# Gated convolution, gated linear attention, then banded attention with pooling, in blocks

A Trainium2 kernel in Tile, and a series of changes to it. Each change is traced through the code, then its result is given.

The sequence is cut into four blocks, and `ORDER` lists the eight stages of every block in the order in which they are traced. Each `project` call takes weights and activations split into a high and a low F32R part, and TensorE adds the partial products in a PSUM tile of pool `pm`, while ScalarE, VectorE and GpSimd do the splitting, the activations and the elementwise part of the norms. Activations travel between stages as pairs in the 32 "x" slots or as tiles in the 24 "f" slots, handed on through `keep`; the residual streams, the `z` tiles from A1z to A1n and C1's carries between blocks go through DRAM tiles, while `halo` and `state` carry over in SBUF. Dependencies between accesses of one tile order the engines, and a tile waits for a slot of its tag until an earlier tile's last access is done.

## The inputs

The reference program's inputs, by name, type and shape:

~~~text
x: float32 [1, 2048, 1024]
meta: float32 [16, 1024]
conv_w_in: float32 [1, 1024, 3072]
conv_b_in: float32 [1, 3072]
conv_w_dw: float32 [1, 31, 1024]
conv_b_dw: float32 [1, 1024]
conv_norm_g: float32 [1, 1024]
conv_norm_b: float32 [1, 1024]
conv_w_out: float32 [1, 1024, 1024]
conv_b_out: float32 [1, 1024]
gla_w_in: float32 [1, 1024, 3088]
gla_w_a2: float32 [1, 16, 512]
gla_b_a: float32 [1, 512]
gla_norm_g: float32 [1, 256]
gla_w_out: float32 [1, 1024, 1024]
post_ln_g: float32 [2, 1024]
post_ln_b: float32 [2, 1024]
pre_norm_g_2: float32 [1, 1024]
w_in_2: float32 [1, 1024, 2304]
rel_bias_2: float32 [32, 8]
attn_sink_2: float32 [1, 8]
pool_w_2: float32 [1, 4, 128, 128]
pool_scale_2: float32 [1, 512]
w_out_2: float32 [1, 1024, 1024]
post_norm_g_2: float32 [1, 1024]
~~~

## The kernel

This version passes the check below.

~~~python
from contextlib import ExitStack
import concourse.bass as bass
import concourse.tile as tile
from concourse import mybir
from concourse._compat import with_exitstack
from concourse.masks import make_identity
F32 = mybir.dt.float32
F32R = mybir.dt.float32r
U8 = mybir.dt.uint8
AF = mybir.ActivationFunctionType
ALU = mybir.AluOpType
AX = mybir.AxisListType
PSUM = bass.MemoryType.PSUM
DRAM = bass.MemoryType.DRAM
P = 128
D = 1024
KT = D // P
META = 16
SEQ = 2048
T = META + SEQ
NB = 4
BT = SEQ // NB
FW = BT + META
TAPS = 31
HALO = TAPS - 1
ALPHA = 4.0 ** 0.25
LN_EPS = 1e-5
RMS_EPS = 1e-6
GH = 4
GV = 256
CB = 128
NC = BT // CB
SUB = 32
WINDOWS = (2, 4, 8, 16)
QH = 8
KEYS = 384
NEG = -1e30
V_BIN, V_BDW, V_NG, V_NB, V_BOUT = 0, 24, 32, 40, 48
V_LG0, V_LB0, V_LG1, V_LB1 = 56, 64, 72, 80
V_BA, V_GN, V_PRE, V_PSC, V_POST = 88, 92, 94, 102, 106
NV = 114
@with_exitstack
def tile_block_pair(
    ctx: ExitStack,
    tc: tile.TileContext,
    xT: bass.AP,
    vecs: bass.AP,
    wdw: bass.AP,
    sink: bass.AP,
    relb: bass.AP,
    onehot: bass.AP,
    outband: bass.AP,
    icnt: bass.AP,
    pool_w: bass.AP,
    w_a2: bass.AP,
    w_a1: bass.AP,
    wA1: bass.AP,
    wA2: bass.AP,
    wB1: bass.AP,
    wB2: bass.AP,
    wC1: bass.AP,
    wC2: bass.AP,
    outT: bass.AP,
):
    nc = tc.nc
    def pool(name, bufs, space=None):
        kw = {} if space is None else {"space": space}
        return ctx.enter_context(tc.tile_pool(name=name, bufs=bufs, **kw))
    cp = pool("const", 1)
    wp = pool("w", 3)
    xp = pool("x", 32)
    fp = pool("f", 24)
    tp = pool("t", TBUFS)
    iop = pool("io", 4)
    sm = pool("sm", 2)
    gp = pool("g", 1)
    dp = pool("d", 1, DRAM)
    pm = pool("pm", 2, PSUM)
    pst = pool("pst", 2, PSUM)
    pa = pool("pa", 2, PSUM)
    po = pool("po", 1, PSUM)
    def fslice(name):
        return fp.tile([P, FS], F32, tag="f", name=name)
    def tslice(name):
        return tp.tile([P, FW], F32, tag="t", name=name)
    def iot(name):
        return iop.tile([P, FW], F32, tag="io", name=name)
    def vcol(base, i):
        return vec[:, base + i:base + i + 1]
    def splits(n):
        return [(0, n)] if n <= 512 else [(0, 272), (272, 256)]
    def cols(n):
        return [(j * P, min(P, n - j * P)) for j in range((n + P - 1) // P)]
    def weights(src, parts=2):
        out = []
        for i in range(parts):
            part = src[:, i * KT // parts:(i + 1) * KT // parts, :]
            shape = list(part.shape)
            raw = wp.tile(shape, F32, tag="raw", name="raw")
            nc.sync.dma_start(raw, part)
            hi = wp.tile(shape, F32R, tag="whi", name="whi", bufs=5)
            nc.scalar.copy(hi, raw)
            lo = wp.tile(shape, F32R, tag="wlo", name="wlo", bufs=5)
            nc.gpsimd.tensor_tensor(lo, raw, hi.bitcast(F32), ALU.subtract)
            out.append((hi, lo))
        return out
    def vweights(src):
        out = []
        for i in range(4):
            part = src[i // 2].rearrange("p k m -> p (k m)").rearrange("p (k m) -> p k m", m=GV)[:, 2 * (i % 2):2 * (i % 2) + 2, :]
            raw = wp.tile([P, KT // 2, P], F32, tag="raw", name="raw")
            hi = wp.tile([P, KT // 2, P], F32R, tag="whi", name="whi", bufs=5)
            lo = wp.tile([P, KT // 2, P], F32R, tag="wlo", name="wlo", bufs=5)
            raw, hi, lo = (t.rearrange("p k m -> p (k m)").rearrange("p (k m) -> p k m", m=GV) for t in (raw, hi, lo))
            nc.sync.dma_start(raw, part)
            nc.scalar.copy(hi, raw)
            nc.gpsimd.tensor_tensor(lo, raw, hi.bitcast(F32), ALU.subtract)
            out.append((hi, lo))
        return out
    def product(src, x, outs):
        for i, (hi, lo) in enumerate(weights(src)):
            nk = KT // 2
            for ps, c0, cn in outs:
                for k in range(nk):
                    xh, xl = x[nk * i + k]
                    nc.tensor.matmul(ps, hi[:, k, :], xh[:, c0:c0 + cn], start=(i == 0 and k == 0), stop=False)
                    nc.tensor.matmul(ps, hi[:, k, :], xl[:, c0:c0 + cn], start=False, stop=False)
                for k in range(nk):
                    nc.tensor.matmul(ps, lo[:, k, :], x[nk * i + k][0][:, c0:c0 + cn], start=False,
                                     stop=(i == 1 and k == nk - 1))
    def project(src, x, n, name, o=0):
        outs = []
        for c0, cn in splits(n):
            ps = pm.tile([P, 512], F32, tag="mm", name=name)
            outs.append((ps[:, :cn], o + c0, cn))
        product(src, x, outs)
        return [(ps, c0 - o, cn) for ps, c0, cn in outs]
    def pair(name):
        return (xp.tile([P, FW], F32R, tag="x", name=name + "h"), xp.tile([P, FW], F32R, tag="x", name=name + "l"))
    def split_pair(pr, f, n):
        nc.scalar.copy(pr[0][:, :n], f[:, :n])
        nc.vector.tensor_tensor(pr[1][:, :n], f[:, :n], pr[0][:, :n].bitcast(F32), ALU.subtract)
    def rstd_bcast(ssum, c0, cn, scale, eps):
        st = pst.tile([P, NC, P], F32, tag="st", name="st")
        rs = gp.tile([P, 8], F32, tag="rs", name="rs", bufs=2)
        cc = cols(cn)
        nf = sum(1 for _, m in cc if m == P)
        for j, (o, m) in enumerate(cc):
            nc.tensor.transpose(st[:m, j, :], ssum[:, c0 + o:c0 + o + m], ident)
        for m, a, b in ((P, 0, nf),) + (((cc[-1][1], nf, nf + 1),) if nf < len(cc) else ()):
            nc.vector.reduce_sum(rs[:m, a:b], st[:m, a:b, :], axis=AX.X)
            nc.vector.tensor_scalar(rs[:m, a:b], rs[:m, a:b], scale, eps, ALU.mult, ALU.add)
            nc.gpsimd.tensor_tensor(rs[:m, a:b], rs[:m, a:b], mhalf[:m, a:b], ALU.pow)
        rb = pst.tile([P, 512], F32, tag="st", name="rb")
        for j, (o, m) in enumerate(cc):
            nc.tensor.transpose(rb[:, o:o + m], rs[:m, j:j + 1].to_broadcast([m, P]), ident[:m, :m])
        return rb
    def mean_bcast(msum, c0, cn):
        mb = pst.tile([P, 512], F32, tag="st", name="mb")
        nc.tensor.matmul(mb[:, :cn], omean, msum[:, c0:c0 + cn], start=True, stop=True)
        return mb
    def total(f, n):
        acc = sm.tile([P, FW], F32, tag="sum", name="msum")
        nc.vector.tensor_tensor(acc[:, :n], f[0][:, :n], f[1][:, :n], ALU.add)
        for k in range(2, KT):
            nc.vector.tensor_tensor(acc[:, :n], acc[:, :n], f[k][:, :n], ALU.add)
        return acc
    def squares(f, n):
        acc = sm.tile([P, FW], F32, tag="sum", name="ssum")
        nc.scalar.activation(acc[:, :n], f[0][:, :n], AF.Square)
        for k in range(1, KT):
            sq = tslice("sq")
            nc.scalar.activation(sq[:, :n], f[k][:, :n], AF.Square)
            nc.vector.tensor_tensor(acc[:, :n], acc[:, :n], sq[:, :n], ALU.add)
        return acc
    def center(f, msum, n, bcol=None):
        for c0, cn in splits(n):
            mb = mean_bcast(msum, c0, cn)
            for k in range(KT):
                v = f[k][:, c0:c0 + cn]
                if bcol is None:
                    nc.vector.tensor_tensor(v, v, mb[:, :cn], ALU.subtract)
                else:
                    nc.vector.scalar_tensor_tensor(v, v, bcol[:, k:k + 1], mb[:, :cn], ALU.add, ALU.subtract)
    vec = cp.tile([P, NV], F32, name="vec")
    nc.sync.dma_start(vec, vecs)
    dw = cp.tile([P, KT, TAPS], F32, name="dw")
    nc.sync.dma_start(dw, wdw)
    ident = cp.tile([P, P], F32, name="ident")
    make_identity(nc, ident)
    omean = cp.tile([P, P], F32, name="omean")
    nc.vector.memset(omean, 1.0 / D)
    mhalf = cp.tile([P, 8], F32, name="mhalf")
    nc.vector.memset(mhalf, -0.5)
    halo = cp.tile([P, KT, HALO], F32, name="halo")
    nc.vector.memset(halo, 0.0)
    state = cp.tile([P, GH, GV], F32, name="state")
    wa1 = cp.tile([P, KT, 32], F32, name="wa1")
    nc.sync.dma_start(wa1, w_a1)
    ict = cp.tile([P, 4, 16], F32, name="ict")
    nc.sync.dma_start(ict, icnt)
    nsink = cp.tile([P, QH], F32, name="nsink")
    snk = cp.tile([P, QH], F32, name="snk")
    nc.sync.dma_start(snk, sink[0:1, :].to_broadcast([P, QH]))
    nc.vector.tensor_scalar(nsink, snk, -1.0, None, ALU.mult)
    bsum = cp.tile([P, 1], F32, name="bsum")
    nc.vector.reduce_sum(bsum, vec[:, V_BOUT:V_BOUT + 8], axis=AX.X)
    bps = pst.tile([P, 512], F32, tag="st", name="bps")
    nc.tensor.matmul(bps[:, 0:1], omean, bsum, start=True, stop=True)
    bcen = cp.tile([P, KT], F32, name="bcen")
    nc.vector.tensor_scalar(bcen, vec[:, V_BOUT:V_BOUT + 8], bps[:, 0:1], 1.0 / ALPHA, ALU.subtract, ALU.mult)
    LEVELS = (1, 2, 4, 8, 16)
    lm = cp.tile([P, len(LEVELS), NC, SUB // 2], U8, name="lm")
    eye = cp.tile([P, SUB], F32, name="eye")
    blkm = cp.tile([P, P // SUB], F32, name="blkm")
    mt = cp.tile([P, P], F32, name="mt")
    nc.gpsimd.memset(mt[:, 0:4], 1.0)
    nc.gpsimd.affine_select(mt[:, 0:4], mt[:, 0:4], pattern=[[-SUB, 4]], compare_op=ALU.is_ge, fill=0.0, base=0,
                            channel_multiplier=1)
    nc.gpsimd.affine_select(blkm, mt[:, 0:4], pattern=[[SUB, 4]], compare_op=ALU.is_ge, fill=0.0, base=SUB - 1,
                            channel_multiplier=-1)
    nc.vector.reduce_sum(eye, ident.rearrange("p (i j) -> p j i", j=SUB), axis=AX.X)
    for li, b in enumerate(LEVELS):
        v = mt[:, 0:64].rearrange("p (i j) -> p i j", j=b)
        nc.gpsimd.memset(mt[:, 0:64], 1.0)
        nc.gpsimd.affine_select(v, v, pattern=[[-2 * b, 64 // b], [0, b]], compare_op=ALU.is_ge, fill=0.0,
                                base=0, channel_multiplier=1)
        nc.gpsimd.affine_select(v, v, pattern=[[2 * b, 64 // b], [0, b]], compare_op=ALU.is_ge, fill=0.0,
                                base=b - 1, channel_multiplier=-1)
        nc.vector.reduce_sum(mt[:, 64:80], mt[:, 0:64].rearrange("p (i j) -> p j i", j=16), axis=AX.X)
        for c in range(NC):
            nc.vector.tensor_copy(lm[:, li, c, :], mt[:, 64:80])
    rb_sb = cp.tile([32, QH], F32, name="rb_sb")
    nc.sync.dma_start(rb_sb, relb)
    oh = fslice("oh")[:32, :512]
    nc.sync.dma_start(oh, onehot)
    ob = fslice("ob")[:, :512]
    nc.sync.dma_start(ob, outband[0:1, :].to_broadcast([P, 512]))
    bdram = dp.tile([QH, P, 512], F32, name="bdram")
    for h in range(QH):
        rps = pst.tile([P, 512], F32, tag="st", name="rps")
        nc.tensor.matmul(rps, rb_sb[:, h:h + 1].to_broadcast([32, P]), oh, start=True, stop=True)
        rsb = iot("rsb")[:, :512]
        nc.vector.tensor_tensor(rsb, rps, ob, ALU.add)
        nc.sync.dma_start(bdram[h], rsb)
    def load_bias(dst, h):
        src = bdram[h]
        nc.sync.dma_start(dst, bass.AP(src.tensor, src.offset + 127, [[511, P], [1, KEYS]]))
    h1d = dp.tile([P, KT, T], F32, name="h1d")
    h2d = dp.tile([P, KT, SEQ], F32, name="h2d")
    blk = [(0, FW)] + [(META + BT * b, BT) for b in range(1, NB)]
    keep = {}
    def A1(b):
        t0, n = blk[b]
        x = []
        for k in range(KT):
            f = iot("h0")
            nc.sync.dma_start(f[:, :n], xT[:, k, t0:t0 + n])
            pr = pair("h0")
            split_pair(pr, f, n)
            x.append(pr)
        c = []
        for k in range(KT):
            glu = fslice("glu")
            nc.gpsimd.tensor_copy(glu[:, 0:HALO], halo[:, k, :])
            sg = tslice("sg")
            for ps, c0, cn in project(wA1[KT + k], x, n, "pg"):
                nc.scalar.activation(sg[:, c0:c0 + cn], ps, AF.Sigmoid, bias=vcol(V_BIN, KT + k))
            for ps, c0, cn in project(wA1[k], x, n, "pq"):
                nc.vector.scalar_tensor_tensor(glu[:, HALO + c0:HALO + c0 + cn], ps, vcol(V_BIN, k),
                                               sg[:, c0:c0 + cn], ALU.add, ALU.mult)
            nc.gpsimd.tensor_copy(halo[:, k, :], glu[:, n:n + HALO])
            now = tc.cur_priority
            tc.cur_priority = now + CONV_LATER
            acc = sm.tile([P, FW], F32, tag="acc", name="acc")
            nc.vector.tensor_scalar(acc[:, :n], glu[:, 1:1 + n], dw[:, k, 1:2], vcol(V_BDW, k), ALU.mult, ALU.add)
            for j in range(2, TAPS):
                nc.vector.scalar_tensor_tensor(acc[:, :n], glu[:, j:j + n], dw[:, k, j:j + 1], acc[:, :n],
                                               ALU.mult, ALU.add)
            nc.vector.scalar_tensor_tensor(glu[:, :n], glu[:, :n], dw[:, k, 0:1], acc[:, :n], ALU.mult, ALU.add)
            tc.cur_priority = now + 50
            c.append(glu)
        keep["A1", b] = x, c
    def A1z(b):
        t0, n = blk[b]
        x, c = keep.pop(("A1", b))
        zd = dp.tile([P, KT, FW], F32, name=f"zd{b}")
        for k in range(KT):
            z = iot("z")
            for ps, c0, cn in project(wA1[2 * KT + k], x, n, "pz"):
                nc.scalar.activation(z[:, c0:c0 + cn], ps, AF.Silu, bias=vcol(V_BIN, 2 * KT + k))
            nc.sync.dma_start(zd[:, k, :n], z[:, :n])
        keep["conv", b] = c, zd
    def A1n(b):
        t0, n = blk[b]
        c, zd = keep.pop(("conv", b))
        center(c, total(c, n), n)
        ssum = squares(c, n)
        for c0, cn in splits(n):
            rb = rstd_bcast(ssum, c0, cn, 1.0 / D, LN_EPS)
            for k in range(KT):
                v = c[k][:, c0:c0 + cn]
                nc.vector.tensor_tensor(v, v, rb[:, :cn], ALU.mult)
        for k in range(KT):
            z = iot("zl")
            nc.sync.dma_start(z[:, :n], zd[:, k, :n])
            v = c[k][:, :n]
            nc.scalar.activation(v, v, AF.Silu, bias=vcol(V_NB, k), scale=vcol(V_NG, k))
            nc.vector.tensor_tensor(v, v, z[:, :n], ALU.mult)
        keep["g", b] = c
    def pairs(f, n, name):
        x = []
        for v in f:
            pr = pair(name)
            split_pair(pr, v, n)
            x.append(pr)
        return x
    def residual_norm(x, wsrc, res, n, bcol, g, bb, dst):
        f = []
        for m in range(KT):
            r = iot("res")
            nc.sync.dma_start(r[:, :n], res[:, m, :])
            v = fslice("hf")
            for ps, c0, cn in project(wsrc[m], x, n, "py"):
                nc.vector.scalar_tensor_tensor(v[:, c0:c0 + cn], ps, 1.0 / ALPHA, r[:, c0:c0 + cn],
                                               ALU.mult, ALU.add)
            f.append(v)
        center(f, total(f, n), n, bcol)
        ssum = squares(f, n)
        for c0, cn in splits(n):
            rb = rstd_bcast(ssum, c0, cn, 1.0 / D, LN_EPS / (ALPHA * ALPHA))
            for k in range(KT):
                v = f[k][:, c0:c0 + cn]
                nc.vector.tensor_tensor(v, v, rb[:, :cn], ALU.mult)
        for k in range(KT):
            v = f[k][:, :n]
            nc.scalar.activation(v, v, AF.Identity, bias=vcol(bb, k), scale=vcol(g, k))
            nc.sync.dma_start(dst[:, k, :], v)
        return f
    def A2(b):
        t0, n = blk[b]
        x = pairs(keep.pop(("g", b)), n, "g")
        f = residual_norm(x, wA2, xT[:, :, t0:t0 + n], n, bcen, V_LG0, V_LB0, h1d[:, :, t0:t0 + n])
        keep["h1", b] = pairs(f, n, "h1")
    def B1(b):
        t0, n = blk[b]
        mo = n - BT
        x = keep.pop(("h1", b))
        wa2 = gp.tile([P, 768], F32, tag="ge", name="wa2", bufs=1)[:, :512]
        nc.sync.dma_start(wa2, w_a2)
        a1 = gp.tile([P, FW], F32, tag="a1", name="a1")
        for c0, cn in splits(n):
            ps = pm.tile([P, 512], F32, tag="mm", name="pa1")
            for i in range(2 * KT):
                g = i % 4
                xx = x[i // 2][i % 2].bitcast(F32)
                nc.tensor.matmul(ps[32 * g:32 * g + 32, :cn], wa1[:, i // 2, :], xx[:, c0:c0 + cn], start=(i < 4),
                                 stop=(i >= 2 * KT - 4))
            nc.scalar.copy(a1[:, c0:c0 + cn], ps[:, :cn])
        ox = [None] * KT
        def heads(h):
            gam = fslice("gam")
            for c0, cn in splits(n):
                ps = pm.tile([P, 512], F32, tag="mm", name="pgate")
                nc.tensor.matmul(ps[:, :cn], wa2[:, h * P:(h + 1) * P], a1[:, c0:c0 + cn], start=True, stop=True)
                v = gam[:, c0:c0 + cn]
                e = tslice("e")
                nc.scalar.activation(e[:, :cn], ps[:, :cn], AF.Abs, bias=vcol(V_BA, h))
                nc.vector.tensor_scalar(v, ps[:, :cn], vcol(V_BA, h), 0.0, ALU.add, ALU.min)
                nc.scalar.activation(e[:, :cn], e[:, :cn], AF.Exp, scale=-1.0)
                nc.scalar.activation(e[:, :cn], e[:, :cn], AF.Ln, bias=1.0)
                nc.vector.tensor_tensor(v, v, e[:, :cn], ALU.subtract)
                nc.scalar.activation(v, v, AF.Exp, scale=1.0 / 16.0)
            q = fslice("q")[:, :BT]
            kk = fslice("k")
            for ps, c0, cn in project(wB1[h], x, BT, "pq", mo):
                nc.scalar.mul(q, ps, 128.0 ** -0.5)
            for ps, c0, cn in project(wB1[GH + h], x, n, "pk"):
                nc.scalar.copy(kk[:, c0:c0 + cn], ps)
            vts = [fslice("v"), fslice("v")]
            vt = [vts[i // 2][:, (i % 2) * GV:(i % 2 + 1) * GV] for i in range(NC)]
            toks = [(i, mo + i * CB, CB) for i in range(NC)]
            if mo:
                vt.append(gp.tile([META, GV], F32, tag="vo", name="vm"))
                toks.append((NC, 0, META))
            wv = vweights(wB1[2 * GH + 2 * h:2 * GH + 2 * h + 2])
            for t, o, m in toks:
                ps = pm.tile([P, 512], F32, tag="mm", name="pv")
                d = ps[:m, :GV]
                for k in range(KT):
                    (hi, lo), kq = wv[k // 2], k % 2
                    xh, xl = x[k]
                    nc.tensor.matmul(d, xh[:, o:o + m], hi[:, kq, :], start=(k == 0), stop=False)
                    nc.tensor.matmul(d, xh[:, o:o + m], lo[:, kq, :], start=False, stop=False)
                    nc.tensor.matmul(d, xl[:, o:o + m], hi[:, kq, :], start=False, stop=(k == KT - 1))
                nc.scalar.copy(vt[t], d)
            rs = []
            for e in range(2):
                r = fslice("r")
                for ps, c0, cn in project(wB1[4 * GH + 2 * h + e], x, BT, "pr", mo):
                    nc.scalar.activation(r[:, :BT], ps, AF.Silu)
                rs.append(r)
            return gam, q, kk, vt, rs
        def scan(h, gam, q, kk, vt, rs):
            S = state[:, h, :]
            if mo:
                km = kk[:, 0:META]
                tot = gam[:, 0:META]
                lv = 1
                while lv < META:
                    k4 = km.rearrange("p (i c j) -> p i c j", c=2, j=lv)
                    t4 = tot.rearrange("p (i c) -> p i c", c=2)
                    nb2 = META // (2 * lv)
                    nc.vector.tensor_tensor(k4[:, :, 0, :], k4[:, :, 0, :],
                                            t4[:, :, 1:2].to_broadcast([P, nb2, lv]), ALU.mult)
                    if lv * 2 < META:
                        nt = gp.tile([P, 8], F32, tag="tm", name="tm", bufs=2)
                        nc.vector.tensor_tensor(nt[:, :nb2], t4[:, :, 0], t4[:, :, 1], ALU.mult)
                        tot = nt[:, :nb2]
                    lv *= 2
                pt = pa.tile([P, 512], F32, tag="pa", name="ptm")
                nc.tensor.transpose(pt[:META, :P], km, ident)
                kT = tslice("kTm")
                nc.scalar.copy(kT[:META, :P], pt[:META, :P])
                pS = pa.tile([P, 512], F32, tag="pa", name="pSm")
                nc.tensor.matmul(pS[:, :GV], kT[:META, :P], vt[NC], start=True, stop=True)
                nc.vector.tensor_copy(S, pS[:, :GV])
            kx = kk[:, mo:mo + BT]
            gx = gam[:, mo:mo + BT]
            pd = pa.tile([P, NC, P], F32, tag="pa", name="pd")
            pl = pa.tile([P, NC, P], F32, tag="pa", name="pl")
            def sub_pairs(col, width, rhs):
                for c in range(NC):
                    for i in range(CB // SUB):
                        o = c * CB + i * SUB
                        nc.tensor.matmul(pd[SUB * i:SUB * (i + 1), c, col:col + width], kx[:, o:o + SUB],
                                         rhs(o // SUB), start=True, stop=True)
            sub_pairs(0, SUB, lambda j: q[:, j * SUB:(j + 1) * SUB])
            nc.vector.tensor_tensor(q, q, gx, ALU.mult)
            tot = gx
            lv = 1
            while lv < CB:
                nb2 = BT // (2 * lv)
                q4 = q.rearrange("p (i c j) -> p i c j", c=2, j=lv)
                k4 = kx.rearrange("p (i c j) -> p i c j", c=2, j=lv)
                t3 = tot.rearrange("p (i c) -> p i c", c=2)
                if lv < SUB:
                    per = SUB // (2 * lv)
                    sub_pairs(SUB + 16 * LEVELS.index(lv), 16,
                              lambda j: q4[:, j * per:(j + 1) * per, 1, :])
                else:
                    col = 0 if lv == SUB else SUB
                    for c in range(NC):
                        for i in range(CB // (2 * lv)):
                            o = c * CB + 2 * lv * i
                            nc.tensor.matmul(pl[2 * lv * i:2 * lv * i + lv, c, col:col + lv], kx[:, o:o + lv],
                                             q[:, o + lv:o + 2 * lv], start=True, stop=True)
                nc.vector.tensor_tensor(q4[:, :, 1, :], q4[:, :, 1, :],
                                        t3[:, :, 0:1].to_broadcast([P, nb2, lv]), ALU.mult)
                nc.vector.tensor_tensor(k4[:, :, 0, :], k4[:, :, 0, :],
                                        t3[:, :, 1:2].to_broadcast([P, nb2, lv]), ALU.mult)
                nt = gp.tile([P, BT // 2], F32, tag="tot", name="tot", bufs=2)
                nc.vector.tensor_tensor(nt[:, :nb2], t3[:, :, 0], t3[:, :, 1], ALU.mult)
                tot = nt[:, :nb2]
                lv *= 2
            db = gp.tile([P, NC, SUB], F32, tag="db", name="db", bufs=2)
            nc.vector.tensor_tensor(db, pd[:, :, 0:SUB], eye.unsqueeze(1).to_broadcast([P, NC, SUB]), ALU.mult)
            for li, lv in enumerate(LEVELS):
                c0 = SUB + 16 * li
                nc.vector.copy_predicated(
                    db.rearrange("p c (i h j) -> p c i h j", h=2, j=lv)[:, :, :, 1, :],
                    lm[:, li].rearrange("p c (i j) -> p c i j", j=lv),
                    pd[:, :, c0:c0 + 16].rearrange("p c (i j) -> p c i j", j=lv))
            att = tslice("att")[:, :BT].rearrange("p (c t) -> p c t", c=NC)
            nc.vector.tensor_tensor(att.rearrange("p c (i t) -> p c i t", t=SUB),
                                    db.unsqueeze(2).to_broadcast([P, NC, CB // SUB, SUB]),
                                    blkm.unsqueeze(1).unsqueeze(3).to_broadcast([P, NC, CB // SUB, SUB]), ALU.mult)
            for r0 in (0, 64):
                nc.scalar.copy(att[r0:r0 + 32, :, r0 + 32:r0 + 64], pl[r0:r0 + 32, :, 0:32])
            nc.scalar.copy(att[0:64, :, 64:128], pl[0:64, :, 32:96])
            pt = pa.tile([P, 512], F32, tag="pa", name="pt")
            for i in range(NC):
                nc.tensor.transpose(pt[:, i * P:(i + 1) * P], kx[:, i * CB:(i + 1) * CB], ident)
            kT = tslice("kT")[:, :BT].rearrange("p (c d) -> p c d", c=NC)
            nc.scalar.copy(kT, pt.rearrange("p (c d) -> p c d", c=NC))
            oo = po.tile([P, 2, 512], F32, tag="po", name="oo")
            for i in range(NC):
                s = slice(i * CB, (i + 1) * CB)
                for e in range(2):
                    es = slice(e * P, (e + 1) * P)
                    nc.tensor.matmul(oo[:, e, s], vt[i][:, es], att[:, i, :], start=True, stop=False)
                    nc.tensor.matmul(oo[:, e, s], S[:, es], q[:, s], start=False, stop=True)
                pS = pa.tile([P, 512], F32, tag="pa", name="pS")
                nc.tensor.matmul(pS[:, :GV], kT[:, i, :], vt[i], start=True, stop=True)
                nc.vector.scalar_tensor_tensor(S, S, tot[:, i:i + 1], pS[:, :GV], ALU.mult, ALU.add)
            ssum = sm.tile([P, FW], F32, tag="sum", name="gsum")
            sq = tslice("gsq")
            nc.scalar.activation(ssum[:, :BT], oo[:, 0, :], AF.Square)
            nc.scalar.activation(sq[:, :BT], oo[:, 1, :], AF.Square)
            nc.vector.tensor_tensor(ssum[:, :BT], ssum[:, :BT], sq[:, :BT], ALU.add)
            for e in range(2):
                v = rs[e][:, :BT]
                nc.vector.scalar_tensor_tensor(v, oo[:, e, :], vcol(V_GN, e), v, ALU.mult, ALU.mult)
            rb = rstd_bcast(ssum, 0, BT, 1.0 / GV, RMS_EPS)
            for e in range(2):
                v = rs[e]
                nc.vector.tensor_tensor(v[:, :BT], v[:, :BT], rb, ALU.mult)
                pr = pair("o")
                split_pair(pr, v, BT)
                ox[2 * h + e] = pr
        for h in range(GH):
            scan(h, *heads(h))
        keep["o", b] = ox
    def B2(b):
        t0, n = blk[b]
        mo = n - BT
        s0 = b * BT
        f = residual_norm(keep.pop(("o", b)), wB2, h1d[:, :, t0 + mo:t0 + n], BT, None, V_LG1, V_LB1,
                          h2d[:, :, s0:s0 + BT])
        rb = rstd_bcast(squares(f, BT), 0, BT, 1.0 / D, RMS_EPS)
        x = []
        for k in range(KT):
            v = f[k][:, :BT]
            nc.vector.tensor_tensor(v, v, rb, ALU.mult)
            xh, xl = pair("h2")
            nc.scalar.mul(xh[:, :BT], v, vcol(V_PRE, k))
            nc.vector.scalar_tensor_tensor(xl[:, :BT], v, vcol(V_PRE, k), xh[:, :BT].bitcast(F32),
                                           ALU.mult, ALU.subtract)
            x.append((xh, xl))
        keep["h2", b] = x
    cq = dp.tile([P, 4, 2, P], F32R, name="cq")
    cga = dp.tile([P, 4, P], F32, name="cga")
    cu = dp.tile([P, 4, 136], F32, name="cu")
    cgp = dp.tile([P, 4, P], F32, name="cgp")
    cka = dp.tile([P, 2, 2, P], F32R, name="cka")
    ckl = dp.tile([P, 2, P], F32R, name="ckl")
    cvc = dp.tile([P, 2, P], F32, name="cvc")
    def C1(b):
        x = keep.pop(("h2", b))
        last = b == NB - 1
        q0 = max(0, b * BT - P)
        q1 = SEQ if last else (b + 1) * BT - P
        nq = q1 - q0
        pre = b * BT - q0
        win = [(a, wd, [None] * KT) for a, wd in ([(0, nq)] if nq <= 512 else [(0, 384), (384, nq - 384)])]
        def proj(m, evac):
            for ps, c0, cn in project(wC1[m], x, BT, "pc"):
                evac(ps)
        ka = gp.tile([P, 2, 6, P], F32R, tag="ka", name="ka")
        kl = gp.tile([P, 6, P], F32R, tag="kl", name="kl")
        vc = fslice("vc")[:, :512].rearrange("p (c t) -> p c t", c=4)
        vo = gp.tile([P, 2, P], F32, tag="vo", name="vo")
        if b:
            nc.gpsimd.dma_start(ka[:, :, 0:2, :], cka)
            nc.gpsimd.dma_start(kl[:, 0:2, :], ckl)
            nc.sync.dma_start(vo, cvc)
        def put_keys(ps):
            p4 = ps.rearrange("p (c t) -> p c t", c=4)
            for e in range(2):
                r = slice(64 * e, 64 * e + 64)
                o = slice(64 - 64 * e, 128 - 64 * e)
                nc.scalar.copy(ka[r, e, 2:6, :], p4[r])
                nc.scalar.copy(ka[o, e, 2:6, :], p4[r])
                nc.vector.tensor_tensor(kl[r, 2:6, :], p4[r], ka[r, e, 2:6, :].bitcast(F32), ALU.subtract)
        proj(4, put_keys)
        vT = tslice("vT")[:, :512]
        proj(5, lambda ps: nc.scalar.copy(vT, ps))
        pv = pa.tile([P, 512], F32, tag="pa", name="pvt")
        for i in range(4):
            nc.tensor.transpose(pv[:, i * P:(i + 1) * P], vT[:, i * P:(i + 1) * P], ident)
        nc.scalar.copy(vc, pv.rearrange("p (c t) -> p c t", c=4))
        if not last:
            nc.gpsimd.dma_start(cka, ka[:, :, 4:6, :])
            nc.gpsimd.dma_start(ckl, kl[:, 4:6, :])
            nc.sync.dma_start(cvc, vc[:, 2:4, :])
        def vblock(i):
            return vo[:, i, :] if i < 2 else vc[:, i - 2, :]
        for j in range(4):
            qt = [fp.tile([P, FS], F32R, tag="f", name="qt")[:, :512] for _ in range(2)]
            qc = gp.tile([P, 2, P], F32R, tag="qc", name="qc", bufs=2)
            if b:
                nc.gpsimd.dma_start(qc, cq[:, j])
            def put_q(ps):
                for e in range(2):
                    r = slice(64 * e, 64 * e + 64)
                    o = slice(64 - 64 * e, 128 - 64 * e)
                    nc.scalar.mul(qt[e][r, :], ps[r], 0.125)
                    nc.vector.scalar_tensor_tensor(qt[e][o, :], ps[r], 0.125, qt[e][r, :].bitcast(F32),
                                                   ALU.mult, ALU.subtract)
            proj(j, put_q)
            if not last:
                for e in range(2):
                    nc.gpsimd.dma_start(cq[:, j, e], qt[e][:, 384:512])
            sg = fslice("sga")
            sc_ = gp.tile([P, P], F32, tag="sc", name="sgac")
            if b:
                nc.sync.dma_start(sc_, cga[:, j, :])
            proj(6 + j, lambda ps: nc.scalar.activation(sg[:, :BT], ps, AF.Silu))
            if not last:
                nc.sync.dma_start(cga[:, j, :], sg[:, 384:512])
            bias = gp.tile([P, 2, KEYS], F32, tag="ge", name="bias")
            for e in range(2):
                load_bias(bias[:, e, :], 4 * e + j)
            av = {}
            for c0, cn, px in win:
                av[c0] = tslice("at")
            for i in range(nq // P):
                qb = q0 // P + i
                k0 = qb - 1 if qb else 0
                k1 = min(qb + 2, SEQ // P)
                r0 = k0 - (4 * b - 2)
                r1 = r0 + k1 - k0
                nk = (k1 - k0) * P
                b0 = (k0 - qb + 1) * P
                t0 = i * P - pre
                if t0 < 0:
                    qv = [qc[:, e, :] for e in range(2)]
                    gv = sc_
                else:
                    qv = [qt[e][:, t0:t0 + P] for e in range(2)]
                    gv = sg[:, t0:t0 + P]
                pr = [tslice("pr") for _ in range(2)]
                mx = gp.tile([P, 2], F32, tag="mx", name="mx", bufs=2)
                nm = gp.tile([P, 2], F32, tag="nm", name="nm", bufs=2)
                es = gp.tile([P, 2], F32, tag="es", name="es", bufs=2)
                rw = gp.tile([P, 2], F32, tag="rw", name="rw", bufs=2)
                for e in range(2):
                    r = slice(64 * e, 64 * e + 64)
                    sc = pa.tile([P, 512], F32, tag="pa", name="sc")
                    nc.tensor.matmul(sc[:, :nk], qv[e], ka[:, e, r0:r1, :], start=True, stop=False)
                    nc.tensor.matmul(sc[:, :nk], qv[e][r], kl[r, r0:r1, :], start=False, stop=True)
                    nc.vector.tensor_tensor_reduce(pr[e][:, :nk], sc[:, :nk], bias[:, e, b0:b0 + nk], 1.0, -3e38,
                                                   ALU.add, ALU.max, mx[:, e:e + 1])
                nc.vector.scalar_tensor_tensor(nm, mx, -1.0, nsink[:, j:j + 5:4], ALU.mult, ALU.min)
                for e in range(2):
                    nc.scalar.activation(pr[e][:, :nk], pr[e][:, :nk], AF.Exp, bias=nm[:, e:e + 1],
                                         accum_out=rw[:, e:e + 1])
                nc.vector.tensor_tensor(es, snk[:, j:j + 5:4], nm, ALU.add)
                nc.scalar.activation(es, es, AF.Exp)
                nc.vector.tensor_tensor(rw, rw, es, ALU.add)
                nc.vector.reciprocal(rw, rw)
                pt_ = [tslice("pT") for _ in range(2)]
                for e in range(2):
                    nc.vector.tensor_scalar(pr[e][:, :nk], pr[e][:, :nk], rw[:, e:e + 1], None, ALU.mult)
                    tr = pa.tile([P, 512], F32, tag="pa", name="tr")
                    for kb in range(k1 - k0):
                        nc.tensor.transpose(tr[:, kb * P:(kb + 1) * P], pr[e][:, kb * P:(kb + 1) * P], ident)
                    nc.scalar.copy(pt_[e][:, :nk], tr[:, :nk])
                ov = pst.tile([P, 512], F32, tag="st", name="ov")
                for kb in range(k1 - k0):
                    for e in range(2):
                        r = slice(64 * e, 64 * e + 64)
                        nc.tensor.matmul(ov[r, :P], vblock(r0 + kb)[:, r], pt_[e][:, kb * P:(kb + 1) * P],
                                         start=(kb == 0), stop=(kb == k1 - k0 - 1))
                c0 = [w[0] for w in win if w[0] <= i * P][-1]
                nc.vector.tensor_tensor(av[c0][:, i * P - c0:(i + 1) * P - c0], ov[:, :P], gv, ALU.mult)
            for c0, cn, px in win:
                px[j] = pair("at")
                split_pair(px[j], av[c0], cn)
        for g in range(4):
            W = WINDOWS[g]
            left = W // 2
            uc = gp.tile([P, 136], F32, tag="uc", name="uc")
            if b:
                nc.sync.dma_start(uc, cu[:, g, :])
            pw = gp.tile([P, P], F32, tag="pw", name="pw")
            nc.sync.dma_start(pw, pool_w[:, g, :])
            us = []
            for c0, cn, px in win:
                u = tslice("u")
                if b == 0:
                    nc.gpsimd.memset(u[:, 0:8], 0.0)
                elif c0 == 0:
                    nc.gpsimd.tensor_copy(u[:, 0:136], uc)
                if last and c0 + cn == nq:
                    nc.gpsimd.memset(u[:, 8 + cn:16 + cn], 0.0)
                us.append(u)
            def put_u(ps):
                for (c0, cn, px), u in zip(win, us):
                    lo = max(q0 + c0 - 8, b * BT)
                    hi = min(q0 + c0 + cn + 8, (b + 1) * BT)
                    o = lo - (q0 + c0) + 8
                    nc.scalar.copy(u[:, o:o + hi - lo], ps[:, lo - b * BT:hi - b * BT])
                if not last:
                    un = gp.tile([P, 136], F32, tag="un", name="un")
                    nc.scalar.copy(un, ps[:, 376:512])
                    nc.sync.dma_start(cu[:, g, :], un)
            proj(10 + g, put_u)
            sg = fslice("sgp")
            sc_ = gp.tile([P, P], F32, tag="sc", name="sgpc")
            if b:
                nc.sync.dma_start(sc_, cgp[:, g, :])
            proj(14 + g, lambda ps: nc.scalar.activation(sg[:, :BT], ps, AF.Silu))
            if not last:
                nc.sync.dma_start(cgp[:, g, :], sg[:, 384:512])
            for (c0, cn, px), u in zip(win, us):
                acc, width, step = u, cn + 16, 1
                for lv in range(g + 1):
                    nx = tslice("us")
                    width -= step
                    nc.gpsimd.tensor_tensor(nx[:, :width], acc[:, 0:width], acc[:, step:step + width], ALU.add)
                    acc = nx
                    step *= 2
                a0 = 8 - left
                if b == 0 and c0 == 0:
                    nc.vector.tensor_tensor(acc[:, a0:a0 + 8], acc[:, a0:a0 + 8], ict[:, g, 0:8], ALU.mult)
                if last and c0 + cn == nq:
                    nc.vector.tensor_tensor(acc[:, a0 + cn - 8:a0 + cn], acc[:, a0 + cn - 8:a0 + cn],
                                            ict[:, g, 8:16], ALU.mult)
                y = tslice("y")
                nc.vector.scalar_tensor_tensor(y[:, :cn], acc[:, a0:a0 + cn], 1.0 / W, u[:, 8:8 + cn],
                                               ALU.mult, ALU.subtract)
                pp = pa.tile([P, 512], F32, tag="pa", name="pp")
                nc.tensor.matmul(pp[:, :cn], pw, y[:, :cn], start=True, stop=True)
                v = tslice("pl")
                e0 = pre if c0 == 0 else 0
                if e0:
                    nc.vector.scalar_tensor_tensor(v[:, :e0], pp[:, :e0], vcol(V_PSC, g), sc_, ALU.mult, ALU.mult)
                t0 = c0 + e0 - pre
                nc.vector.scalar_tensor_tensor(v[:, e0:cn], pp[:, e0:cn], vcol(V_PSC, g), sg[:, t0:t0 + cn - e0],
                                               ALU.mult, ALU.mult)
                px[4 + g] = pair("pl")
                split_pair(px[4 + g], v, cn)
        keep["mix", b] = [(px, q0 + c0, cn) for c0, cn, px in win]
    def C2(b):
        for x, s0, n in keep.pop(("mix", b)):
            ssum = sm.tile([P, FW], F32, tag="sum", name="ysum")
            yf = []
            for m in range(KT):
                y = fslice("y")
                for ps, c0, cn in project(wC2[m], x, n, "py"):
                    nc.scalar.copy(y[:, :n], ps)
                    if m == 0:
                        nc.scalar.activation(ssum[:, :n], ps, AF.Square)
                    else:
                        sq = tslice("sq")
                        nc.scalar.activation(sq[:, :n], ps, AF.Square)
                        nc.vector.tensor_tensor(ssum[:, :n], ssum[:, :n], sq[:, :n], ALU.add)
                yf.append(y)
            rb = rstd_bcast(ssum, 0, n, 1.0 / D, RMS_EPS)
            for m in range(KT):
                r = iot("resf")
                nc.sync.dma_start(r[:, :n], h2d[:, m, s0:s0 + n])
                v = yf[m][:, :n]
                nc.vector.tensor_tensor(v, v, rb[:, :n], ALU.mult)
                nc.vector.scalar_tensor_tensor(v, v, vcol(V_POST, m), r[:, :n], ALU.mult, ALU.add)
                nc.sync.dma_start(outT[:, m, s0:s0 + n], v)
    STAGES = {"A1": A1, "A1z": A1z, "A1n": A1n, "A2": A2, "B1": B1, "B2": B2, "C1": C1, "C2": C2}
    for st in ORDER.split():
        MARK(st)
        STAGES[st[:-1]](int(st[-1]))
MARK = lambda name: None
FS = 558
TBUFS = 7
CONV_LATER = 3000
ORDER = """
A10 A1z0 A11 A1n0 A20 A1z1
B10 A12 B20 A1z2 A1n1 C10 A21 C20
B11 A13 B21 A1z3 A1n2 C11 A22 C21
B12 B22 A1n3 C12 A23 C22 B13 B23 C13 C23
"""
def _bucket_constants():
    import numpy as np
    S = KEYS + P - 1
    rel = np.arange(S) - 127 - P
    n = np.abs(rel)
    nf = np.maximum(n, 1).astype(np.float32)
    large = 8 + (np.log(nf / np.float32(8)) / np.float32(np.log(16.0)) * np.float32(8)).astype(np.int32)
    large = np.minimum(large, 15)
    bucket = np.where(rel > 0, 16, 0) + np.where(n < 8, n, large)
    onehot = np.zeros((32, 512), np.float32)
    inside = n <= 128
    onehot[bucket[inside], np.arange(S)[inside]] = 1.0
    out = np.zeros((1, 512), np.float32)
    out[:, :S][:, ~inside] = NEG
    ic = np.ones((4, 16), np.float32)
    for g, w in enumerate(WINDOWS):
        left, right = w // 2, w - 1 - w // 2
        for i, t in enumerate(list(range(8)) + list(range(SEQ - 8, SEQ))):
            cnt = min(t + right + 1, SEQ) - max(t - left, 0)
            ic[g, i] = np.float32(w) / np.float32(cnt)
    return onehot, out, np.ascontiguousarray(np.broadcast_to(ic, (P, 4, 16)))
def _layout(x, meta, conv_w_in, conv_b_in, conv_w_dw, conv_b_dw, conv_norm_g, conv_norm_b, conv_w_out, conv_b_out,
            gla_w_in, gla_w_a2, gla_b_a, gla_norm_g, gla_w_out, post_ln_g, post_ln_b, pre_norm_g_2, w_in_2,
            rel_bias_2, attn_sink_2, pool_w_2, pool_scale_2, w_out_2, post_norm_g_2):
    import numpy as np
    def tiles(w):
        k, m = w.shape
        return w.reshape(k // P, P, m // P, P).transpose(2, 1, 0, 3)
    def col(v):
        return np.asarray(v).reshape(-1, P).T
    xT = np.concatenate([meta, x[0]], axis=0).T.reshape(KT, P, T).transpose(1, 0, 2)
    vecs = np.concatenate([
        col(conv_b_in[0]), col(conv_b_dw[0]), col(conv_norm_g[0]), col(conv_norm_b[0]), col(conv_b_out[0]),
        col(post_ln_g[0]), col(post_ln_b[0]), col(post_ln_g[1]), col(post_ln_b[1]),
        col(gla_b_a[0]), col(gla_norm_g[0]), col(pre_norm_g_2[0]), col(pool_scale_2[0]), col(post_norm_g_2[0])],
        axis=1)
    wdw = conv_w_dw[0].T.reshape(KT, P, TAPS).transpose(1, 0, 2)
    gw = gla_w_in[0]
    wv = gw[:, 1024:2048].reshape(2, 4, P, GH, GV).transpose(3, 0, 2, 1, 4).reshape(2 * GH, P, KT, P)
    wB1 = np.concatenate([tiles(gw[:, :1024]), wv, tiles(gw[:, 2048:3072])], axis=0)
    wa1 = np.pad(gw[:, 3072:].reshape(KT, P, 16).transpose(1, 0, 2), ((0, 0), (0, 0), (0, 16)))
    wa2 = np.tile(np.pad(gla_w_a2[0], ((0, 16), (0, 0))), (4, 1))
    perm = np.concatenate([np.concatenate([np.arange(64) + 64 * j, np.arange(64) + 64 * (4 + j)]) for j in range(4)])
    wi = w_in_2[0]
    wi = np.concatenate([wi[:, perm], wi[:, 512:768], wi[:, 768 + perm], wi[:, 1280:]], axis=1)
    wo = np.concatenate([w_out_2[0][perm], w_out_2[0][512:]], axis=0)
    onehot, out, ic = _bucket_constants()
    return {
        "xT": xT, "vecs": vecs, "wdw": wdw, "sink": attn_sink_2, "relb": rel_bias_2, "onehot": onehot,
        "outband": out, "icnt": ic, "pool_w": pool_w_2[0].transpose(1, 0, 2), "w_a2": wa2, "w_a1": wa1,
        "wA1": tiles(conv_w_in[0]), "wA2": tiles(conv_w_out[0]), "wB1": wB1,
        "wB2": tiles(gla_w_out[0]), "wC1": tiles(wi), "wC2": tiles(wo),
    }
def kernel(**inputs):
    import numpy as _np
    import concourse.bacc as _bacc
    import concourse.tile as _tile
    from concourse import mybir as _mybir
    from concourse.bass_utils import run_bass_kernel_spmd as _run
    nc = _bacc.Bacc("TRN2", target_bir_lowering=False, num_devices=1)
    arrays, args = {}, []
    for name, a in _layout(**{k: _np.asarray(v) for k, v in inputs.items()}).items():
        a = _np.ascontiguousarray(a)
        arrays[f"in_{name}_dram"] = a
        args.append(nc.dram_tensor(f"in_{name}_dram", a.shape, _mybir.dt.from_np(a.dtype), kind="ExternalInput").ap())
    args.append(nc.dram_tensor("out_0_dram", (P, KT, SEQ), _mybir.dt.float32, kind="ExternalOutput").ap())
    with _tile.TileContext(nc) as tc:
        tile_block_pair(tc, *args)
    r = _run(nc, [arrays], core_ids=[0])
    o = r.results[0]["out_0_dram"]
    return _np.ascontiguousarray(o.transpose(2, 1, 0).reshape(1, SEQ, D))
~~~

## The check

Each version is built for the chip and then run in the instruction-level simulator with its race detector on. The run must end, and the outputs must be finite and agree with the reference within bounds. A version can fail by a data race (a PSUM bank conflict among them), a semaphore race, a deadlock, NaN or inf, wrong values, a read of memory that it has not written, or a refusal by the build. The simulator fills memory that was never written with NaN and refuses most reads of bytes that still belong to an earlier tile. Tile gives a tile its slot at its first write; tiles of one tag take their slots in the order in which the code first writes them, while other ready work may be reordered; a deadlock over slots is found when the kernel is built.

## Change 1, to the kernel above

~~~diff
--- before.py
+++ after.py
@@ -750,14 +750,14 @@
         MARK(st)
         STAGES[st[:-1]](int(st[-1]))
 MARK = lambda name: None
-FS = 558
-TBUFS = 7
+FS = 560
+TBUFS = 8
 CONV_LATER = 3000
 ORDER = """
 A10 A1z0 A11 A1n0 A20 A1z1
 B10 A12 B20 A1z2 A1n1 C10 A21 C20
 B11 A13 B21 A1z3 A1n2 C11 A22 C21
-B12 B22 A1n3 C12 A23 C22 B13 B23 C13 C23
+B12 A1n3 A23 B22 C12 B13 C22 B23 C13 C23
 """
 def _bucket_constants():
     import numpy as np
~~~

The change raises FS to 560 and TBUFS to 8, and reorders the last line of ORDER so that A1n3 and A23 precede B22 and B13 precedes C22. Two things are to be checked: whether all SBUF pools, with the added "t" slot, fit in a partition, and whether the 32 "x" slots cover the pairs live in C12 while block 3's "h1" pairs await B13.

Pool `t` has `TBUFS` slots of `[P, FW]`, 2,112 bytes each, so eight take 16,896 bytes per partition. `FS = 560` is free: 558 columns are 2,232 bytes, which 32-byte padding already made 2,240, and 24 slots take 53,760. `w` takes 26,624, `x` 67,584, `io` and `sm` 8,448 each, `const` 10,016: 191,776 in all. The Trainium skill's page on SBUF gives about 208 KiB usable, which leaves at most 21,216 bytes. Pool `g` needs 23,040: `ka` 6,144, `ge` and `kl` 3,072 each, `a1` 2,112, `tot` and `qc` 2,048 each, `vo` and `db` 1,024 each, `uc`, `un`, `sc` and `pw` 2,112, small tiles 384. It is at least 1,824 bytes short.

On "x", A23's "h1" pairs hold 16 slots until B13, and B22's "h2" pairs hold 16 until C12's `proj(14 + g, ...)` at g = 3. The first "at" pair is written before that, so 32 slots do not cover C12 in code order. Scheduling would meet this when `_tile.TileContext(nc)` closes; the pools are laid out earlier, as `tile_block_pair` ends, and the build stops there.

Verdict: the build refuses it.

Result: the version was refused by the build.

~~~text
ValueError: Not enough space for pool "g" with 22.5 kb per partition, max_allocated=0 in MemoryType.SB. There was 20.5625 kb per partition left
  Pool allocated at kernel.py:68
  line 829, in kernel: tile_block_pair(tc, *args)
~~~

## Change 2, to the kernel above

~~~diff
--- before.py
+++ after.py
@@ -1,3 +1,4 @@
+from collections import deque
 from contextlib import ExitStack
 import concourse.bass as bass
 import concourse.tile as tile
@@ -128,12 +129,24 @@
                 for k in range(nk):
                     nc.tensor.matmul(ps, lo[:, k, :], x[nk * i + k][0][:, c0:c0 + cn], start=False,
                                      stop=(i == 1 and k == nk - 1))
+    background = deque()
+    def tick(steps=1):
+        while steps and background:
+            try:
+                next(background[0])
+                steps -= 1
+            except StopIteration:
+                background.popleft()
+    def drain():
+        while background:
+            tick()
     def project(src, x, n, name, o=0):
         outs = []
         for c0, cn in splits(n):
             ps = pm.tile([P, 512], F32, tag="mm", name=name)
             outs.append((ps[:, :cn], o + c0, cn))
         product(src, x, outs)
+        tick(STEPS)
         return [(ps, c0 - o, cn) for ps, c0, cn in outs]
     def pair(name):
         return (xp.tile([P, FW], F32R, tag="x", name=name + "h"), xp.tile([P, FW], F32R, tag="x", name=name + "l"))
@@ -394,6 +407,7 @@
                     nc.tensor.matmul(d, xh[:, o:o + m], lo[:, kq, :], start=False, stop=False)
                     nc.tensor.matmul(d, xl[:, o:o + m], hi[:, kq, :], start=False, stop=(k == KT - 1))
                 nc.scalar.copy(vt[t], d)
+                tick()
             rs = []
             for e in range(2):
                 r = fslice("r")
@@ -425,6 +439,7 @@
                 pS = pa.tile([P, 512], F32, tag="pa", name="pSm")
                 nc.tensor.matmul(pS[:, :GV], kT[:META, :P], vt[NC], start=True, stop=True)
                 nc.vector.tensor_copy(S, pS[:, :GV])
+                yield
             kx = kk[:, mo:mo + BT]
             gx = gam[:, mo:mo + BT]
             pd = pa.tile([P, NC, P], F32, tag="pa", name="pd")
@@ -463,6 +478,7 @@
                 nc.vector.tensor_tensor(nt[:, :nb2], t3[:, :, 0], t3[:, :, 1], ALU.mult)
                 tot = nt[:, :nb2]
                 lv *= 2
+                yield
             db = gp.tile([P, NC, SUB], F32, tag="db", name="db", bufs=2)
             nc.vector.tensor_tensor(db, pd[:, :, 0:SUB], eye.unsqueeze(1).to_broadcast([P, NC, SUB]), ALU.mult)
             for li, lv in enumerate(LEVELS):
@@ -478,11 +494,13 @@
             for r0 in (0, 64):
                 nc.scalar.copy(att[r0:r0 + 32, :, r0 + 32:r0 + 64], pl[r0:r0 + 32, :, 0:32])
             nc.scalar.copy(att[0:64, :, 64:128], pl[0:64, :, 32:96])
+            yield
             pt = pa.tile([P, 512], F32, tag="pa", name="pt")
             for i in range(NC):
                 nc.tensor.transpose(pt[:, i * P:(i + 1) * P], kx[:, i * CB:(i + 1) * CB], ident)
             kT = tslice("kT")[:, :BT].rearrange("p (c d) -> p c d", c=NC)
             nc.scalar.copy(kT, pt.rearrange("p (c d) -> p c d", c=NC))
+            yield
             oo = po.tile([P, 2, 512], F32, tag="po", name="oo")
             for i in range(NC):
                 s = slice(i * CB, (i + 1) * CB)
@@ -493,6 +511,7 @@
                 pS = pa.tile([P, 512], F32, tag="pa", name="pS")
                 nc.tensor.matmul(pS[:, :GV], kT[:, i, :], vt[i], start=True, stop=True)
                 nc.vector.scalar_tensor_tensor(S, S, tot[:, i:i + 1], pS[:, :GV], ALU.mult, ALU.add)
+                yield
             ssum = sm.tile([P, FW], F32, tag="sum", name="gsum")
             sq = tslice("gsq")
             nc.scalar.activation(ssum[:, :BT], oo[:, 0, :], AF.Square)
@@ -501,7 +520,9 @@
             for e in range(2):
                 v = rs[e][:, :BT]
                 nc.vector.scalar_tensor_tensor(v, oo[:, e, :], vcol(V_GN, e), v, ALU.mult, ALU.mult)
+            yield
             rb = rstd_bcast(ssum, 0, BT, 1.0 / GV, RMS_EPS)
+            yield
             for e in range(2):
                 v = rs[e]
                 nc.vector.tensor_tensor(v[:, :BT], v[:, :BT], rb, ALU.mult)
@@ -509,12 +530,13 @@
                 split_pair(pr, v, BT)
                 ox[2 * h + e] = pr
         for h in range(GH):
-            scan(h, *heads(h))
+            background.append(scan(h, *heads(h)))
         keep["o", b] = ox
     def B2(b):
         t0, n = blk[b]
         mo = n - BT
         s0 = b * BT
+        drain()
         f = residual_norm(keep.pop(("o", b)), wB2, h1d[:, :, t0 + mo:t0 + n], BT, None, V_LG1, V_LB1,
                           h2d[:, :, s0:s0 + BT])
         rb = rstd_bcast(squares(f, BT), 0, BT, 1.0 / D, RMS_EPS)
@@ -682,7 +704,7 @@
                     o = lo - (q0 + c0) + 8
                     nc.scalar.copy(u[:, o:o + hi - lo], ps[:, lo - b * BT:hi - b * BT])
                 if not last:
-                    un = gp.tile([P, 136], F32, tag="un", name="un")
+                    un = gp.tile([P, 136], F32, tag="uc", name="un", bufs=2)
                     nc.scalar.copy(un, ps[:, 376:512])
                     nc.sync.dma_start(cu[:, g, :], un)
             proj(10 + g, put_u)
@@ -753,6 +775,7 @@
 FS = 558
 TBUFS = 7
 CONV_LATER = 3000
+STEPS = 2
 ORDER = """
 A10 A1z0 A11 A1n0 A20 A1z1
 B10 A12 B20 A1z2 A1n1 C10 A21 C20
~~~

The change makes scan a generator queued in background, advanced by tick and finished by drain in B2, and moves un to tag "uc" with bufs=2. Two things are to be checked: whether uc and un, requested with different bufs, can share tag "uc", and whether each scan's read of vm is traced before the next heads call first writes the single "vo" slot.

`gp = pool("g", 1)` gives a tag one slot unless a request says otherwise. In C10 at g = 0, `uc = gp.tile([P, 136], F32, tag="uc", name="uc")` is requested whatever b is, since `if b:` guards only its DMA. `proj(10 + g, put_u)` then calls `put_u`, block 0 is not `last`, and `un` asks for the same tag with `bufs=2`. One tag is one set of slots, and every request must come to the same count, as `wa2` and `bias` do for "ge" with 1 and 1. Here 2 meets 1, and the build refuses the request.

Only block 0 writes `vm`. A scan reads it in the matmul into `pSm`, ahead of its first `yield`. A `heads` call makes eight steps before its `vm` copy and five after it; a scan has 16 yields. `heads(1)` starts scan 0; `heads(2)` gives scan 0 three steps and scan 1 five; `heads(3)` gives scan 1 six and scan 2 two. Each read is traced before the next copy, so "vo" holds, and the request in C10 alone stops the build.

Verdict: the build refuses it.

Result: the version was refused by the build.

~~~text
AssertionError: In a pool, same tags must have the same bufs, align_bytes and offset, but bufs 2 != 1 or align_bytes 32 != 32 or offset None != None for uc
  line 773, in tile_block_pair: STAGES[st[:-1]](int(st[-1]))
  line 710, in C1: proj(10 + g, put_u)
  line 570, in proj: evac(ps)
  line 707, in put_u: un = gp.tile([P, 136], F32, tag="uc", name="un", bufs=2)
~~~

## Change 3, to the kernel above

This one passes the check and is taken as given; a later change starts from it.

~~~diff
--- before.py
+++ after.py
@@ -1,3 +1,4 @@
+from collections import deque
 from contextlib import ExitStack
 import concourse.bass as bass
 import concourse.tile as tile
@@ -128,6 +129,17 @@
                 for k in range(nk):
                     nc.tensor.matmul(ps, lo[:, k, :], x[nk * i + k][0][:, c0:c0 + cn], start=False,
                                      stop=(i == 1 and k == nk - 1))
+    background = deque()
+    def tick(steps=1):
+        while steps and background:
+            try:
+                next(background[0])
+                steps -= 1
+            except StopIteration:
+                background.popleft()
+    def drain():
+        while background:
+            tick()
     def project(src, x, n, name, o=0):
         outs = []
         for c0, cn in splits(n):
~~~

## Change 4, to the kernel above

~~~diff
--- before.py
+++ after.py
@@ -381,7 +381,7 @@
             vt = [vts[i // 2][:, (i % 2) * GV:(i % 2 + 1) * GV] for i in range(NC)]
             toks = [(i, mo + i * CB, CB) for i in range(NC)]
             if mo:
-                vt.append(gp.tile([META, GV], F32, tag="vo", name="vm"))
+                vt.append(gp.tile([META, GV], F32, tag="vm", name="vm"))
                 toks.append((NC, 0, META))
             wv = vweights(wB1[2 * GH + 2 * h:2 * GH + 2 * h + 2])
             for t, o, m in toks:
@@ -592,7 +592,7 @@
                 for e in range(2):
                     nc.gpsimd.dma_start(cq[:, j, e], qt[e][:, 384:512])
             sg = fslice("sga")
-            sc_ = gp.tile([P, P], F32, tag="sc", name="sgac")
+            sc_ = gp.tile([P, P], F32, tag="sc", name="sgac", bufs=2)
             if b:
                 nc.sync.dma_start(sc_, cga[:, j, :])
             proj(6 + j, lambda ps: nc.scalar.activation(sg[:, :BT], ps, AF.Silu))
@@ -660,10 +660,10 @@
         for g in range(4):
             W = WINDOWS[g]
             left = W // 2
-            uc = gp.tile([P, 136], F32, tag="uc", name="uc")
+            uc = gp.tile([P, 136], F32, tag="uc", name="uc", bufs=2)
             if b:
                 nc.sync.dma_start(uc, cu[:, g, :])
-            pw = gp.tile([P, P], F32, tag="pw", name="pw")
+            pw = gp.tile([P, P], F32, tag="pw", name="pw", bufs=2)
             nc.sync.dma_start(pw, pool_w[:, g, :])
             us = []
             for c0, cn, px in win:
@@ -682,12 +682,12 @@
                     o = lo - (q0 + c0) + 8
                     nc.scalar.copy(u[:, o:o + hi - lo], ps[:, lo - b * BT:hi - b * BT])
                 if not last:
-                    un = gp.tile([P, 136], F32, tag="un", name="un")
+                    un = gp.tile([P, 136], F32, tag="un", name="un", bufs=2)
                     nc.scalar.copy(un, ps[:, 376:512])
                     nc.sync.dma_start(cu[:, g, :], un)
             proj(10 + g, put_u)
             sg = fslice("sgp")
-            sc_ = gp.tile([P, P], F32, tag="sc", name="sgpc")
+            sc_ = gp.tile([P, P], F32, tag="sc", name="sgpc", bufs=2)
             if b:
                 nc.sync.dma_start(sc_, cgp[:, g, :])
             proj(14 + g, lambda ps: nc.scalar.activation(sg[:, :BT], ps, AF.Silu))
@@ -750,14 +750,14 @@
         MARK(st)
         STAGES[st[:-1]](int(st[-1]))
 MARK = lambda name: None
-FS = 558
-TBUFS = 7
+FS = 560
+TBUFS = 8
 CONV_LATER = 3000
 ORDER = """
 A10 A1z0 A11 A1n0 A20 A1z1
 B10 A12 B20 A1z2 A1n1 C10 A21 C20
 B11 A13 B21 A1z3 A1n2 C11 A22 C21
-B12 B22 A1n3 C12 A23 C22 B13 B23 C13 C23
+B12 A1n3 A23 B22 C12 B13 C22 B23 C13 C23
 """
 def _bucket_constants():
     import numpy as np
~~~

The change gives vm its own tag, sets bufs=2 on the "sc", "uc", "pw" and "un" tiles, raises FS and TBUFS, and reorders the last line of ORDER. Two things are to be checked: whether the "x" slots suffice in C12 while block 3's "h1" pairs are held for B13, and whether the enlarged pools together fit in an SBUF partition.

A23 ends with `pairs(f, n, "h1")`: eight pairs, 16 "x" slots, read until B13, which now follows C12. B22 makes 16 more for "h2", and C12 reads these up to `proj(14 + g, ...)` at g = 3. `px[j] = pair("at")` at j = 0 comes before that projection, so in code order its first tile is the 33rd on 32 slots. Scheduling would meet that shortage, when `_tile.TileContext(nc)` closes. The pools are laid out earlier, as `tile_block_pair` ends.

Each enlarged tag is requested with one count, "sc" with 2 and 2. In bytes per partition, pool `g` took 23,040 in the kernel above; `vm` adds 1,024, `sc` and `pw` 512 each, `uc` and `un` 544 each, which makes 26,176. The other pools take 10,016 for `const`, 26,624 for `w`, 67,584 for `x`, 53,760 for `f`, 16,896 for eight "t" slots, and 8,448 each for `io` and `sm`: 191,776. Out of the roughly 208 KiB that the Trainium skill's SBUF page counts as usable, at most 21,216 bytes remain. Pool `g` is at least 4,960 bytes short, and the build stops at the memory.

Verdict: the build refuses it.

Result: the version was refused by the build.

~~~text
ValueError: Not enough space for pool "g" with 25.5625 kb per partition, max_allocated=0 in MemoryType.SB. There was 20.5625 kb per partition left
  Pool allocated at kernel.py:68
  line 829, in kernel: tile_block_pair(tc, *args)
~~~

## Change 5, on top of change 3

~~~diff
--- before.py
+++ after.py
@@ -146,6 +146,7 @@
             ps = pm.tile([P, 512], F32, tag="mm", name=name)
             outs.append((ps[:, :cn], o + c0, cn))
         product(src, x, outs)
+        tick(STEPS)
         return [(ps, c0 - o, cn) for ps, c0, cn in outs]
     def pair(name):
         return (xp.tile([P, FW], F32R, tag="x", name=name + "h"), xp.tile([P, FW], F32R, tag="x", name=name + "l"))
@@ -406,6 +407,7 @@
                     nc.tensor.matmul(d, xh[:, o:o + m], lo[:, kq, :], start=False, stop=False)
                     nc.tensor.matmul(d, xl[:, o:o + m], hi[:, kq, :], start=False, stop=(k == KT - 1))
                 nc.scalar.copy(vt[t], d)
+                tick()
             rs = []
             for e in range(2):
                 r = fslice("r")
@@ -437,6 +439,7 @@
                 pS = pa.tile([P, 512], F32, tag="pa", name="pSm")
                 nc.tensor.matmul(pS[:, :GV], kT[:META, :P], vt[NC], start=True, stop=True)
                 nc.vector.tensor_copy(S, pS[:, :GV])
+                yield
             kx = kk[:, mo:mo + BT]
             gx = gam[:, mo:mo + BT]
             pd = pa.tile([P, NC, P], F32, tag="pa", name="pd")
@@ -475,6 +478,7 @@
                 nc.vector.tensor_tensor(nt[:, :nb2], t3[:, :, 0], t3[:, :, 1], ALU.mult)
                 tot = nt[:, :nb2]
                 lv *= 2
+                yield
             db = gp.tile([P, NC, SUB], F32, tag="db", name="db", bufs=2)
             nc.vector.tensor_tensor(db, pd[:, :, 0:SUB], eye.unsqueeze(1).to_broadcast([P, NC, SUB]), ALU.mult)
             for li, lv in enumerate(LEVELS):
@@ -490,11 +494,13 @@
             for r0 in (0, 64):
                 nc.scalar.copy(att[r0:r0 + 32, :, r0 + 32:r0 + 64], pl[r0:r0 + 32, :, 0:32])
             nc.scalar.copy(att[0:64, :, 64:128], pl[0:64, :, 32:96])
+            yield
             pt = pa.tile([P, 512], F32, tag="pa", name="pt")
             for i in range(NC):
                 nc.tensor.transpose(pt[:, i * P:(i + 1) * P], kx[:, i * CB:(i + 1) * CB], ident)
             kT = tslice("kT")[:, :BT].rearrange("p (c d) -> p c d", c=NC)
             nc.scalar.copy(kT, pt.rearrange("p (c d) -> p c d", c=NC))
+            yield
             oo = po.tile([P, 2, 512], F32, tag="po", name="oo")
             for i in range(NC):
                 s = slice(i * CB, (i + 1) * CB)
@@ -505,6 +511,7 @@
                 pS = pa.tile([P, 512], F32, tag="pa", name="pS")
                 nc.tensor.matmul(pS[:, :GV], kT[:, i, :], vt[i], start=True, stop=True)
                 nc.vector.scalar_tensor_tensor(S, S, tot[:, i:i + 1], pS[:, :GV], ALU.mult, ALU.add)
+                yield
             ssum = sm.tile([P, FW], F32, tag="sum", name="gsum")
             sq = tslice("gsq")
             nc.scalar.activation(ssum[:, :BT], oo[:, 0, :], AF.Square)
@@ -513,7 +520,9 @@
             for e in range(2):
                 v = rs[e][:, :BT]
                 nc.vector.scalar_tensor_tensor(v, oo[:, e, :], vcol(V_GN, e), v, ALU.mult, ALU.mult)
+            yield
             rb = rstd_bcast(ssum, 0, BT, 1.0 / GV, RMS_EPS)
+            yield
             for e in range(2):
                 v = rs[e]
                 nc.vector.tensor_tensor(v[:, :BT], v[:, :BT], rb, ALU.mult)
@@ -521,12 +530,13 @@
                 split_pair(pr, v, BT)
                 ox[2 * h + e] = pr
         for h in range(GH):
-            scan(h, *heads(h))
+            background.append(scan(h, *heads(h)))
         keep["o", b] = ox
     def B2(b):
         t0, n = blk[b]
         mo = n - BT
         s0 = b * BT
+        drain()
         f = residual_norm(keep.pop(("o", b)), wB2, h1d[:, :, t0 + mo:t0 + n], BT, None, V_LG1, V_LB1,
                           h2d[:, :, s0:s0 + BT])
         rb = rstd_bcast(squares(f, BT), 0, BT, 1.0 / D, RMS_EPS)
@@ -765,6 +775,7 @@
 FS = 558
 TBUFS = 7
 CONV_LATER = 3000
+STEPS = 2
 ORDER = """
 A10 A1z0 A11 A1n0 A20 A1z1
 B10 A12 B20 A1z2 A1n1 C10 A21 C20
~~~

The change turns scan into a generator queued in background, advanced by tick from project and the value loop, and finished by drain at B2. Two things are to be checked: whether every ox entry is filled before residual_norm reads it, and whether the "f" and "vo" slots held by queued scans can be released for the later heads and A1 tiles that need them.

`keep["o", b] = ox` stores the list while entries are still None; each scan sets `ox[2 * h + e] = pr` after its last `yield`. `B2` calls `drain()` ahead of `keep.pop(("o", b))`, and `tick` removes a scan only on `StopIteration`, after that tail. All eight entries are therefore filled. No scan calls `project`, so none is resumed while it runs.

A `heads` call writes seven "f" tiles, and eight `glu` tiles of the next block are live. Only `background[0]` advances: it is done with `gam` after the first level, `kk` after `kT`, `q` and the values after the `oo` steps. In `heads(3)`, at the second value tile, scan 1 keeps two `r`, scan 2 seven tiles, `heads(3)` five: 22 of 24 with `glu`. At A12's first `glu`, 9 + 6 + 7 is 22 again, the peak. For "vo", eight steps precede each `vm` copy after the first, and they carry the previous scan past its first `yield`, where `vm` has been read. Until `drain()`, only `heads` and A1 code interleaves with a scan; it takes no "pa", "po", "st", "sum" or "tot" slot, a scan takes no "mm" or weight slot, "t" needs fewer than its seven, and "x" peaks in A12 and A13 at 16 "h0" and 16 "o" tiles, which is 32. Every first write thus waits only on instructions traced before it, and no circle can close.

Verdict: it passes the check.

Result: the version passed the check.

## Change 6, to the kernel above

~~~diff
--- before.py
+++ after.py
@@ -757,7 +757,7 @@
 A10 A1z0 A11 A1n0 A20 A1z1
 B10 A12 B20 A1z2 A1n1 C10 A21 C20
 B11 A13 B21 A1z3 A1n2 C11 A22 C21
-B12 B22 A1n3 C12 A23 C22 B13 B23 C13 C23
+B12 A1n3 A23 B22 C12 B13 C22 B23 C13 C23
 """
 def _bucket_constants():
     import numpy as np
~~~

The change reorders the last line of ORDER so that A1n3 and A23 run before B22, and B13 runs before C22. Two things are to be checked: whether the 32 "x" slots hold block 3's "h1" pairs together with the "h2" and mix pairs of C12, and whether each moved stage finds its keep entry and DRAM carry tiles already produced.

A23 leaves eight "h1" pairs, 16 "x" slots, read until B13, which now follows C12. B22 adds 16 for "h2", and every `proj` of C12 reads them all, the last at `proj(14 + g, ...)` with g = 3. All 32 are taken when `px[j] = pair("at")` needs one. Four `av` tiles then keep four of the seven "t" slots, waiting for `split_pair`. The `v` of g = 0 waits for its "pl" pair with a fifth; `u` and the first `us` of g = 1 hold the last two, and its second `us` gets none. The `u` tiles of g = 2 and g = 3 queue behind it, so `put_u` cannot empty projections 12 and 13, whose `ps` hold both "mm" slots. Projection 17 gets none, so "h2" stays held; B13's projections stand behind it on "mm", so "h1" does too. The circle is closed.

The moved stages do find their inputs: A1z3 stored `keep["conv", 3]`, B12 stored `keep["o", 2]`, and C11 filled `cka`, `cu` and the other carries before C12.

Verdict: it deadlocks.

Result: the version deadlocked.

~~~text
DeadlockException: Deadlock detected!
Tile resf_24255 (needed by I-24256, InstDMACopy from kernel.py::743) is waiting for a slot of tag 'io' of pool 'io' (bufs=4); all of that tag's slots are held by resf_24235, resf_24240, resf_24245, resf_24250.
Tile ath_20578 (needed by I-20580, InstTensorCopy from kernel.py::141) is waiting for a slot of tag 'x' of pool 'x' (bufs=32); all of that tag's slots are held by h1h_19699, h1h_19703, h1h_19707, h1h_19711, h1h_19715, h1h_19719, h1h_19723, h1h_19727, h1l_19700, h1l_19704, h1l_19708, h1l_19712, h1l_19716, h1l_19720, h1l_19724, h1l_19728, h2h_20176, h2h_20181, h2h_20186, h2h_20191, h2h_20196, h2h_20201, h2h_20206, h2h_20211, h2l_20177, h2l_20182, h2l_20187, h2l_20192, h2l_20197, h2l_20202, h2l_20207, h2l_20212.
[cut]
~~~
